# A change to a kernel

A Trainium2 kernel in raw Bass. Each change is traced through the code before it is run; then its result is given, and at the end why.

## The inputs

From the reference program:

~~~python
D_MODEL = 1024
BATCH = 1
SEQ = 512
DEPTH = 2
N_A_LAYERS = DEPTH // 2
N_B_LAYERS = DEPTH - N_A_LAYERS
D_SSM = D_MODEL
SSM_GROUP = 16
N_GROUPS = D_SSM // SSM_GROUP
STATE = 64
N_HEADS = 16
HEAD_DIM = 64
D_ATT = N_HEADS * HEAD_DIM
D_FF = 2816
CONV_W = 3
Q_BLOCK = 128
EPS = 1e-6
DT_MIN = 1e-3
DT_MAX = 1e-1
CTX_LEN = 256
GRID_W = 64
ROPE_BASE = 10000.0
GQA_HEADS = 8
GQA_KV_HEADS = 2
GQA_HEAD_DIM = 64
MLA_HEADS = 8
MLA_Q_RANK = 256
MLA_KV_RANK = 128
MLA_NOPE_DIM = 64
MLA_ROPE_DIM = 32
MLA_V_DIM = 64
ATTN_WIDTH = GQA_HEADS * GQA_HEAD_DIM + MLA_HEADS * MLA_V_DIM
ATTN_SPLITS = (GQA_HEADS * GQA_HEAD_DIM, GQA_KV_HEADS * GQA_HEAD_DIM, GQA_KV_HEADS * GQA_HEAD_DIM,
               MLA_Q_RANK, MLA_KV_RANK, MLA_ROPE_DIM, ATTN_WIDTH)
ATTN_IN = (GQA_HEADS + 2 * GQA_KV_HEADS) * GQA_HEAD_DIM + MLA_Q_RANK + MLA_KV_RANK + MLA_ROPE_DIM + ATTN_WIDTH
HY_WIDTH = D_MODEL
HY_ORDER = 2
HY_SHORT = 3
HY_BANDS = 16
HY_EMB = 1 + 2 * HY_BANDS
HY_FFN = 64
def setup_inputs(seed=0):
    out = dict(first_inputs(seed))
    for name, value in second_inputs(seed + 1).items():
        if name != "x":
            out[name + "_2"] = value
    return out
def setup_inputs(seed=0):
    import zlib
    import numpy as np
    out = dict(_drawn_inputs(seed))
    spreads = {}
    factors = {'norm_mix': 5.403,
     'norm_ffn': 2.794,
     'norm_kv': 5.363,
     'norm_final': 2.871,
     'ssm_a_re': 8.0,
     'ssm_b_re': 3.208,
     'ssm_b_im': 3.172,
     'ssm_c_re': 3.218,
     'ssm_c_im': 3.164,
     'ffn_conv_b': 8.0,
     'ctx_2': 3.129,
     'ada_b_2': 4.483,
     'norm_w_2': 4.952,
     'attn_q_norm_2': 8.0,
     'attn_k_norm_2': 8.0,
     'mla_q_norm_2': 8.0,
     'mla_kv_norm_2': 8.0,
     'hy_conv_b_2': 21.495,
     'hy_ffn_b1_2': 4.393,
     'hy_ffn_b2_2': 3.472,
     'hy_freq_2': 8.0}
    for name, (base, spread) in spreads.items():
        noise = np.random.default_rng([zlib.crc32(name.encode()), seed]).standard_normal(out[name].shape)
        drawn = base * np.exp(spread * noise) if base else spread * noise
        out[name] = __import__('jax').numpy.asarray(drawn.astype(out[name].dtype))
    for name, factor in factors.items():
        out[name] = (out[name] * factor).astype(out[name].dtype)
    return out
~~~

## The kernel

This version passes the check below. Parts that the changes do not touch are left out, as marked.

~~~python
from contextlib import ExitStack
import numpy as np
import concourse.bass as bass
from concourse import mybir
ALU = mybir.AluOpType
ACT = mybir.ActivationFunctionType
AX = mybir.AxisListType
F32 = mybir.dt.float32
F32R = mybir.dt.float32r
P = 128
D = 1024
KT = D // P
# ... lines 13 to 24 left out
PANEL = 8 * 256
SLOTS = 4
# ... lines 27 to 38 left out
for _name, _w in (("mix0", 8), ("mix1", 8), ("ffn0", 8), ("ffn1", 8), ("kv", 8), ("final", 8), ("nw0", 8),
# ... lines 40 to 44 left out
NCOLS = _n
MATS = {n: i for i, n in enumerate(("ident", "ones", "negtri", "negones", "blk", "rope", "later"))}
def build(nc, A, out):
    ctx = ExitStack()
    with ctx:
# ... lines 50 to 53 left out
        X = sb("X", KT * L)[:, :].rearrange("p (k t) -> p k t", k=KT)
        mats = sb("mats", len(MATS) * P)
        cols = sb("cols", NCOLS)
# ... lines 57 to 62 left out
        with nc.sbuf_tensor("Hb", [P, KT * L], F32) as Hb, nc.sbuf_tensor("ring", [P, SLOTS * PANEL], F32) as ring, \
                nc.sbuf_tensor("big", [P, BIG], F32) as big:
            pass
        with nc.sbuf_tensor("h_hi", [P, KT * L], F32R) as h_hi, nc.sbuf_tensor("raw", [P, 4 * HALF], F32) as raw, \
                nc.sbuf_tensor("h_lo", [P, KT * L], F32R) as h_lo, nc.sbuf_tensor("f_hi", [P, FT * L], F32R) as f_hi, \
                nc.sbuf_tensor("f_lo", [P, FT * L], F32R) as f_lo, nc.sbuf_tensor("w_hi", [P, 2 * HALF], F32R) as w_hi, \
                nc.sbuf_tensor("w_lo", [P, 2 * HALF], F32R) as w_lo, \
                nc.sbuf_tensor("ffn_buf", [P, BIG - 2 * FT * L - 4 * HALF], F32) as ffn_buf:
            pass
        with nc.sbuf_tensor("fore", [P, KT * L + SLOTS * PANEL + 26624], F32), \
                nc.sbuf_tensor("tail", [P, BIG - 26624], F32R) as tail:
            pass
        ctx.enter_context(nc.sbuf_tensor("rest", [P, KT * L + SLOTS * PANEL + BIG], F32))
        H = Hb[:, :].rearrange("p (k t) -> p k t", k=KT)
# ... lines 77 to 80 left out
        def col(n, i=0, r=P):
            return cols[0:r, COLS[n] + i:COLS[n] + i + 1]
        bank_full = [sem(f"bank_full{b}") for b in range(8)]
        bank_free = [sem(f"bank_free{b}") for b in range(8)]
        slot_full = [sem(f"slot_full{s}") for s in range(SLOTS)]
        raw_full = [sem(f"raw_full{s}") for s in range(4)]
        S = {n: sem(n) for n in (
            "consts_in", "x_in0", "x_in1", "x_in2", "x_in3", "ssm_in", "sq_ready", "sq_used", "h_ready", "x_ready",
            "dve_step", "act_step", "pool_step", "ssm_par_act", "ba_ready", "pw_ready", "hid_one", "d_in", "ada_in0",
            "ada_in1", "w_hi", "w_lo", "w_read", "h_raw", "yt_hi", "h_hi", "h_lo", "gate_hi", "ada_step",
            "ada_sums", "masks_ready", "ca_ready", "bbz_ready", "x_states", "k_diag", "t_zero", "t_in0", "t_in_pool0", "t_in1", "t_in_pool1", "t_in2", "t_in_pool2", "t_in3", "t_in_pool3",
            "conv_base", "silu_ready", "ln_ready", "sp_raw", "cum_done", "s_lat",
            "rn_ready", "ctx_ready", "lat_scaled", "x_normed", "sq_sum",
            "ks_hi", "ks_both", "qs_hi", "qs_both", "qs_last",
            "q_split", "k_split", "q_both0", "q_both1", "q_both2", "q_both3", "k_both",
            "w3_in", "conv_done", "lo_done", "k_rest", "q_low",
            "v_read",
# ... lines 98 to 104 stand in the diff
        freed, filled, last_release, tile = [0] * 8, [0] * 8, [None] * 8, {}
        turn = [0]
        def take(pe, key, bank=None, n=1, release=None):
            if bank is None:
                bank = turn[0] % 8
                turn[0] += 1
            for r in {last_release[b] for b in range(bank, bank + n)} - {None}:
                pe.wait_ge(*r)
            filled[bank] += 1
            if release is None:
                freed[bank] += 1
                release = (bank_free[bank], freed[bank])
            for b in range(bank, bank + n):
                last_release[b] = release
            assert key not in tile, key
            tile[key] = (bank, filled[bank], release)
            return psum[:, bank:bank + n, :] if n > 1 else psum[:, bank, :]
# ... lines 122 to 124 left out
        def full(key):
            return bank_full[tile[key][0]], tile[key][1]
        def free(key):
            return tile[key][2]
        def fills(ins, key):
            ins.then_inc(bank_full[tile[key][0]], 1)
# ... lines 131 to 133 left out
        loads, occupant, loaded, ring_turn = [], [[] for _ in range(SLOTS)], [0] * SLOTS, [0]
        def panel(pe, src, kts, width=256):
            s = ring_turn[0] % slots_used[0]
            ring_turn[0] += 1
            loads.append([src, ring[:, s * PANEL:s * PANEL + kts * width], slot_full[s], occupant[s]])
            loaded[s] += 16
            pe.wait_ge(slot_full[s], loaded[s])
            return s, ring[:, s * PANEL:s * PANEL + kts * width].rearrange("p (k n) -> p k n", k=kts)
        def panel_done(s, after):
            occupant[s] = [after]
# ... lines 144 to 155 left out
        def half_panel(pe, src, kts):
            n = len(half_read)
            half_width.append(kts * P)
            after = raw_after[n % 4] if n - half_first[0] < 4 else [(S["w_lo"], n - 3)]
            loads.append([src, raw[:, (n % 4) * HALF:(n % 4) * HALF + kts * P], raw_full[n % 4], after])
# ... lines 161 to 167 left out
        def leave_halves(h_read):
# ... lines 169 to 171 left out
            ring_turn[0] = 0
# ... lines 173 to 199 left out
        AP = ring[:, 3 * PANEL:3 * PANEL + 2048].rearrange("p (a j r g) -> p a j r g", a=2, j=SIZE, r=2)
# ... lines 201 to 203 left out
        BBZ = ring[:, 2 * PANEL:3 * PANEL].rearrange("p (r g h) -> p r g h", r=2, g=GH)
# ... lines 205 to 221 left out
        SM = small[:, :].rearrange("p (a g) -> p a g", g=32)
# ... lines 223 to 274 left out
        WT = [Hb[:, 0:ZW], Hb[:, ZW:2 * ZW], Hb[:, 2 * ZW:3 * ZW], ring[:, 2 * PANEL:2 * PANEL + ZW]]
# ... lines 276 to 334 left out
        def norm_src(name):
# ... lines 336 to 349 left out
            return [X[:, k, :] for k in range(KT)], L, "ones", D
        R_RELEASE = {"final": ("x_normed", 8), "nw0": ("lat_scaled", 8), "ctx": ("ctx_ready", 8),
                     "final2": ("out_done", 8)}
        WIDE_NORMS = ("mix0", "ffn0", "kv", "ffn1", "ctx", "nw0", "nw1", "final2")
        SUMMED = {"ffn0": 8, "kv": 16, "ffn1": 24, "nw0": 40, "nw1": 58, "final2": 66}
        def sq_of(name, k):
            if name in ("mix0", "ffn0", "ffn1"):
# ... lines 357 to 384 left out
        def _(pe):
            n_sq = [0]
            nh = [0]
            def keep_clock(n, bank=None):
                b = turn[0] % 8 if bank is None else bank
# ... lines 390 to 393 left out
            def sum_product(o, w, v, first, last):
                for j in range(4):
                    i = pe.matmul(o[32 * j:32 * j + 32, 0:P], w, v[:, j * P:(j + 1) * P], start=first, stop=last,
                                  skip_group_check=True)
                return i
            def sums_before(name):
                o = take(pe, ("norm", name))
# ... lines 401 to 405 left out
            def sums_last(name):
# ... lines 407 to 409 left out
                fills(sum_product(ps(("norm", name)), w, sq_of(name, KT - 1), False, True), ("norm", name))
            def factor(name):
                def mid(t):
# ... lines 413 to 415 left out
                    if t == 1:
                        if name == "kv":
                            o = take(pe, ("rc", name))
                            pe.wait_ge(S["rn_ready"], WIDE_NORMS.index(name) + 1)
                            fills(pe.transpose(o[:, 0:P], rows_of(name), mat("ident")), ("rc", name))
                        spread(name)
                return mid
            def norm(name):
                src, n, m, _ = norm_src(name)
                o = take(pe, ("norm", name))
                for k in range(len(src)):
                    pe.wait_ge(S["sq_ready"], n_sq[0] + 1)
                    n_sq[0] += 1
                    if name in WIDE_NORMS:
                        for j in range(n // P):
                            i = pe.matmul(o[32 * j:32 * j + 32, 0:P], mat("ones")[:, 0:32],
                                          sq_of(name, k)[:, j * P:(j + 1) * P], start=k == 0, stop=k == len(src) - 1, skip_group_check=True)
                    else:
                        i = pe.matmul(o[:, 0:n], mat(m), sq[:, (k % 4) * L:(k % 4) * L + n], start=k == 0,
                                      stop=k == len(src) - 1)
                    if k < len(src) - 1 and name != "ctx":
                        i.then_inc(S["sq_used"], 1)
                fills(i, ("norm", name))
                if name in WIDE_NORMS and name not in ("mix0", "ctx", "nw1"):
                    spread(name)
            def spread(name):
                key, r, n = ("rb", name), R_RELEASE.get(name), norm_src(name)[1]
                keep_clock(3 if name == "final2" else 0)
                o = take(pe, key, release=r and (S[r[0]], r[1]))
# ... lines 445 to 449 left out
                fills(i, key)
            def x_release(base, m):
                return None if base is None else (S["x_ready"], base + m + 1)
            def lin(name, w, nb, src, kts=KT, wait=None, n=L, ms=2, x_base=None, beside=None):
                for p_ in range(nb):
                    s, wp = panel(pe, w[p_][:, :], kts)
                    for m in range(ms):
                        key = (name, ms * p_ + m)
                        o = take(pe, key, release=x_release(x_base, ms * p_ + m))
                        for k in range(kts):
                            if wait and p_ == 0 and m == 0:
                                wait(k)
                            i = pe.matmul(o[:, 0:n], wp[:, k, m * P:(m + 1) * P], src(k), start=k == 0,
                                          stop=k == kts - 1)
                        fills(i, key)
                        if beside:
                            beside(ms * p_ + m)
# ... lines 467 to 488 stand in the diff
                        fills(pe.transpose(o[:, 0:P], rows_of("mix0"), mat("ident")), ("rb", "mix0"))
                panel_done(s, full(key))
            nh[0] += 8
            for t in range(8):
                key = ("U", t)
                if t == 0:
                    for nb in range(4):
                        for jt in range(2):
                            pe.wait_ge(*free(("u", nb, jt)))
                o = take(pe, key, bank=t % 4)
# ... lines 499 to 503 left out
                fills(i, key)
            for t in range(16):
# ... lines 506 to 508 left out
                o = take(pe, key)
# ... lines 510 to 512 left out
                fills(i, key)
            for t in range(8):
                key = ("V", t)
                o = take(pe, key)
# ... lines 517 to 528 left out
                fills(i, key)
            for t in range(8):
                key = ("K", t)
                o = take(pe, key)
# ... lines 533 to 539 left out
                fills(i, key)
            tiles = [take(pe, ("Y", t)) for t in range(8)]
            for q in range(2):
                for gh in range(2):
                    pe.wait_ge(S[f"t_in{2 * q + gh}"], 64)
                    pe.wait_ge(S[f"t_in_pool{2 * q + gh}"], 64)
                    for t in range(4 * q, 4 * q + 4):
                        for g_ in range(4):
                            pe.matmul(tiles[t][gh * 64:gh * 64 + 64, g_ * P:(g_ + 1) * P], U[:, gh * GH + 4 * t + g_, :],
                                      T[:, gh, q, :, 4 * (t % 4) + g_, :], start=g_ == 0, stop=False, skip_group_check=True)
            pe.wait_ge(S["x_states"], 1)
            for t in range(8):
                for g_ in range(4):
                    gi = 4 * t + g_
                    for gh in range(2):
                        h0 = gh * 64
                        for r, ca in enumerate((CAR, CAI)):
                            i = pe.matmul(tiles[t][h0:h0 + 64, g_ * P:(g_ + 1) * P], XST[h0:h0 + 64, 0:64, r, gi],
                                          ca[h0:h0 + 64, gi, 1:9, :].rearrange("p j h -> p (j h)"),
                                          start=False, stop=r == 1, skip_group_check=True)
                fills(i, ("Y", t))
            for m in range(8):
                key = ("YT", m)
                h0, ci = (m // 4) * 64, m % 4
                o = take(pe, key)
# ... lines 565 to 570 left out
                fills(i, key)
            def lin_split(key_of, w, tiles, hi_wait, lo_wait, beside=None, x_base=None, h=(HHI, HLO), mid=None, row_last=False):
                h_of, l_of = [(lambda k, v=v: v[k] if isinstance(v, list) else v[:, k, :]) for v in h]
                for t in range(tiles):
                    key = key_of(t)
                    o = take(pe, key, release=x_release(x_base, t))
# ... lines 577 to 588 left out
                    fills(i, key)
                    half_read.append(full(key))
# ... lines 591 to 599 left out
            lags_at.append(len(loads) + 4)
            lin_split(lambda t: ("glu", t), A["ssm_w_glu"], 16, lambda k: pe.wait_ge(S["yt_hi"], k + 1),
                      lambda k: pe.wait_ge(*free(("YT", k))))
            def ada_turn(j):
                key = ("ada", j)
                o = take(pe, key)
# ... lines 606 to 608 left out
                fills(i, key)
            def ffn(l):
# ... lines 611 to 613 left out
                lin_split(lambda t: (f"up{l}", t), A[f"ffn_w_up{l}"], 2 * FT, h_hi_wait(f"ffn{l}"), h_lo_wait(f"ffn{l}"), beside,
                          h=H_PARTS[f"ffn{l}"], mid=factor(f"ffn{l}"), row_last=True)
                for m in range(KT):
                    key = (f"down{l}", m)
                    o = take(pe, key, release=x_release(8 + 16 * l, m))
                    for kc in range(3):
                        kn = min(KT, FT - KT * kc)
                        hi, lo = half_panel(pe, A[f"ffn_w_down{l}"][m][:, kc * HALF:kc * HALF + kn * P], kn)
# ... lines 622 to 628 left out
                        if kc < 2:
                            i.then_inc(S["w_read"], 1)
                            half_read.append((S["w_read"], 16 * l + 2 * m + kc + 1))
                        else:
                            fills(i, key)
                            half_read.append(full(key))
                    for j in ADA_DOWN[m - 1] if l == 0 and m else ():
                        ada_turn(j)
                    if m == 3 and l:
                        norm("ctx")
# ... lines 639 to 641 left out
            lin_split(lambda t: ("k", t), A["kv_k"], 8, h_hi_wait("kv"), h_lo_wait("kv"), h=H_PARTS["kv"],
                      mid=factor("kv"), row_last=True, beside=lambda t: ada_turn(ADA_UP + 7) if t == 1 else None)
            for c in range(2):
                tiles = [take(pe, ("v", c, t)) for t in range(4)]
                for q in range(4):
                    hi, lo = half_panel(pe, A["kv_v"][4 * c + q][:, :], KT)
                    hi, lo = (w.rearrange("p k n -> p (k n)").rearrange("p (k n) -> p k n", k=2) for w in (hi, lo))
                    for t in range(4):
# ... lines 650 to 654 left out
                        if q == 3:
                            fills(i, ("v", c, t))
                    if q < 3:
                        i.then_inc(S["v_read"], 1)
                        half_read.append((S["v_read"], 3 * c + q + 1))
                    else:
                        half_read.append(full(("v", c, 3)))
            lin_split(lambda t: ("q", t), A["attn_w_q"], 8, h_hi_wait("mix1"), h_lo_wait("mix1"),
# ... lines 663 to 665 left out
            def scores(h):
# ... lines 667 to 677 left out
                for i in (1, 3, 2, 0):
                    if i == 1:
                        take(pe, ("zA", h), bank=3 * (h % 2) + 1, n=2)
                    if i == 0:
                        take(pe, ("zB", h), bank=3 * (h % 2))
                    pe.matmul(zblk(o, i), KS[:, h, i * P:(i + 1) * P], Q_TWICE[h][:, i * P:L], start=i != 3, stop=False,
                              skip_group_check=True)
                    pe.matmul(zblk(o, i), K_ALONE[h % 2][i], Q_LOW[h // 2][:, i * P:L], start=False, stop=False,
                              skip_group_check=True)
                    m = pe.matmul(zblk(o, i)[:, 0:P], masks[:, 0, :], masks[:, 1, :], start=False, stop=False,
                                  skip_group_check=True)
                    if i == 2:
                        fills(m, ("zA", h))
                fills(m, ("zB", h))
            def cumulate(h):
# ... lines 693 to 696 left out
                def tri(i, sp):
                    return pe.matmul(zblk(o, i), NEGTRI, sp[:, ZAT[i]:ZAT[i] + L - P * i], start=False, stop=True,
                                     skip_group_check=True)
                def later(i, sp):
                    for j in range(i + 1, 4):
                        m = pe.matmul(zblk(o, i, P * (j - i)), NEGONES, sp[:, ZAT[j]:ZAT[j] + L - P * j], start=False,
                                      stop=True, skip_group_check=True)
# ... lines 704 to 715 left out
                m = pe.matmul(zblk(o, 0), NEGTRI, SPL[:, 0:L], start=False, stop=True, skip_group_check=True)
                m.then_inc(S["cum_done"], 1)
            def values(t, late):
# ... lines 719 to 723 left out
                o = ps(key) if late else take(pe, key, bank=6 + t % 2)
# ... lines 725 to 728 left out
                for i in (1, 2, 3) if late else (0,):
                    for h in (2 * t, 2 * t + 1):
                        r = 64 * (h % 2)
                        m = pe.matmul(o[r:r + 64, i * P:L], VT[:, i, h * HD:(h + 1) * HD],
                                      WT[h % 4][:, ZAT[i]:ZAT[i] + L - P * i], start=i == 0, stop=i == 3,
                                      skip_group_check=True)
                if late:
                    fills(m, key)
# ... lines 737 to 745 left out
            lin_split(lambda t: ("wo", t), A["attn_w_o"], 8, o_wait, o_wait, x_base=16, h=(LATE_HI, LATE_LO))
# ... lines 747 to 749 left out
            ring_turn[0] = 2
            kv_s, kvp = panel(pe, A["in_kv"][0][:, :], KT)
            ckv_s, ckvp = panel(pe, A["in_ckv"][0][:, :], KT, width=192)
            lat = lambda k: HA[:, k, LC:LA]
            ctx_k = lambda k: XC[:, k, :]
            def keys(what, seg, src, n):
                wp, c0, c1, r0 = {"ka": (kvp, 0, P, 0), "ckv": (ckvp, 0, P, 0), "kpe": (ckvp, P, 192, 64)}[what]
                o = take(pe, (what, seg))
                for k in range(KT):
                    i = pe.matmul(o[r0:r0 + c1 - c0, 0:n], wp[:, k, c0:c1], src(k), start=k == 0, stop=k == KT - 1)
                fills(i, (what, seg))
            def token_values(seg, src, n):
                o = take(pe, ("va", seg))
# ... lines 763 to 766 left out
                fills(i, ("va", seg))
# ... lines 768 to 779 left out
            norm(SMALL_NORMS[0])
            token_values(1, lat, L)
            norm(SMALL_NORMS[1])
            panel_done(kv_s, full(("va", 1)))
            lat_hi, lat_lo = (lambda k: pe.wait_ge(S["lat_hi"], k + 1)), (lambda k: pe.wait_ge(S["lat_lo"], k + 1))
            lin_split(lambda t: ("cq", t), A["in_cq"], 2, lat_hi, lat_lo, beside=lambda m: norm(SMALL_NORMS[2]) if m else None,
# ... lines 786 to 788 left out
            norm(SMALL_NORMS[3])
            keys("kpe", 1, lat, L)
            panel_done(ckv_s, full(("kpe", 1)))
            lin_split(lambda t: ("qa", t), A["in_q"], 4, lat_hi, lat_lo,
                      beside=lambda m: norm(SMALL_NORMS[4 + m // 2]) if m % 2 == 0 else None, h=(LAT_HI, LAT_LO))
            lin_split(lambda t: ("gate", t), A["in_gate"], 8, lat_hi, lat_lo,
                      beside=lambda m: norm(SMALL_NORMS[6 + m]) if m < 3 else None, h=(LAT_HI, LAT_LO))
# ... lines 796 to 798 left out
            for t in (4, 0, 1, 2, 3):
                key = ("rot", t)
                o = take(pe, key, bank=t)
                fills(pe.matmul(o, mat("rope"), QA[:, t, :] if t < 4 else KA2[:, LC:LA], start=True, stop=True), key)
            s, wp = panel(pe, A["mla_w_uq"][0][:, :], 2, width=1024)
            def queries(key, c, bank):
                o = take(pe, key, bank=bank)
                for k in range(2):
                    i = pe.matmul(o, wp[:, k, c * P:(c + 1) * P], CQ[:, k, :], start=k == 0, stop=k == 1)
                fills(i, key)
            for t in range(4):
                queries(("qm", t), t, bank=(5, 6, 7, 0)[t])
            for g in range(2):
                queries(("qpe", g), 4 + g, bank=(5, 7)[g])
                queries(("qturn", g), 6 + g, bank=(6, 4)[g])
            panel_done(s, full(("qturn", 1)))
            s, wp = panel(pe, A["mla_w_ukv"][0][:, :], 1, width=1024)
            for t in range(4):
                for seg, (a, b) in enumerate(((0, LC), (LC, LA))):
                    key = ("km", t, seg)
                    o = take(pe, key, bank=seg + 2 * (t % 2))
                    fills(pe.matmul(o[:, 0:b - a], wp[:, 0, t * P:(t + 1) * P], CKV[:, a:b], start=True, stop=True), key)
            for t in range(6):
                key = ("vm", t)
                o = take(pe, key, bank=t % 4)
                fills(pe.matmul(o, CKV[:, t * P:(t + 1) * P], wp[:, 0, 512:1024], start=True, stop=True), key)
            panel_done(s, full(key))
            def sm_scores(n):
                h, qt = sm_head(n)
                key = ("s", n)
                o = take(pe, key, bank=2 * (n % 2), n=2)
# ... lines 830 to 835 left out
                if n == 32:
                    pe.wait_ge(S["q_pe_in"], 128)
# ... lines 838 to 841 left out
                    pe.wait_ge(S["km_ready"], 8)
# ... lines 843 to 850 left out
                fills(i, key)
            def sm_turn(n):
                for c in range(2):
                    key = ("pt", n, c)
                    o = take(pe, key, bank=4 + c)
# ... lines 856 to 860 left out
                    fills(i, key)
            def sm_values(p_):
                t, q = p_ // 4, p_ % 2
                key = ("o2", p_ // 2)
                if q == 0:
                    take(pe, key, bank=6 + (p_ // 2) % 2)
# ... lines 867 to 874 left out
                for m in range(6):
                    for a in range(2):
                        h = 2 * t + a
                        v = VA[:, m, a * 64:a * 64 + 64] if h < 8 else VM[:, m, (h - 8) * 64:(h - 7) * 64]
                        pe.matmul(o[64 * a:64 * a + 64, q * P:(q + 1) * P], v, PT[(2 * p_ + a) % 4][:, m, :],
                                  start=m == 0, stop=m == 5, skip_group_check=True)
                for a in range(2):
                    pe.wait_ge(S["diag"], 2 * p_ + a + 1)
                    i = pe.matmul(o[64 * a:64 * a + 64, (2 + q) * P:(3 + q) * P], mat("ones")[:, 0:64],
                                  DIAG[:, (2 * p_ + a) % 8, :], start=True, stop=True, skip_group_check=True)
                if q:
                    fills(i, key)
# ... lines 887 to 895 left out
            def hidden(m):
# ... lines 897 to 899 left out
                o = take(pe, ("hid", i_))
                pe.wait_ge(*((S["hid_ready"], 1) if i_ else (S["hid_in"], 32)))
                w, h = (small[0:64, 64:128], HID[0][0:64, :]) if i_ else (small[0:33, 0:64], EMB[0:33, :])
                fills(pe.matmul(o[0:64, :], w, h, start=True, stop=True), ("hid", i_))
            enter_halves([full(("s", 39))])
            lin_split(lambda t: ("wo2", t), A["attn_w_out"], 8, lambda k: pe.wait_ge(S["g_hi"], k + 1),
                      lambda k: pe.wait_ge(S["g_lo"], k + 1), beside=hidden, x_base=32, h=H_PARTS["wo2"])
            leave_halves(full(("wo2", 7)))
            pe.wait_ge(S["hid_ready"], 2)
# ... lines 909 to 911 left out
            def filter_norm(u):
                key = ("nrm", u)
                o = take(pe, key)
                pe.wait_ge(S["abs_sum"], u + 1)
                for c in range(4):
                    i = pe.matmul(o[:, c:c + 1], FSUM[u % 2][:, c * P:(c + 1) * P], mat("ones")[:, 0:1], start=True, stop=True)
                fills(i, key)
            def filters(u):
                for d, t in FILTERS:
                    key = ("f", u, d, t)
                    o = take(pe, key)
# ... lines 923 to 926 left out
                    fills(i, key)
# ... lines 928 to 933 left out
            for u in range(4):
                if u < 3:
                    filters(u + 1)
                for f in range(2):
                    for a, (tab, par) in enumerate(((FWDC, 0), (FWDC, 1), (FWDS, 0), (FWDS, 1))):
                        key = ("fs", u, f, a)
                        o = take(pe, key)
# ... lines 941 to 945 left out
                        fills(i, key)
                if u < 3:
                    filter_norm(u)
            def z_turn(o_, hf):
                for t in range(4):
                    key = ("zt", o_, hf, t)
                    o = take(pe, key)
# ... lines 953 to 958 left out
                    fills(i, key)
            def z_spectrum(o_, hf, f):
                u = 4 * o_ + 2 * hf + f
                for a, (tab, par) in enumerate(((FWDC, 0), (FWDC, 1), (FWDS, 0), (FWDS, 1))):
                    key = ("sp", u, a)
                    o = take(pe, key)
# ... lines 965 to 969 left out
                    fills(i, key)
            def z_back(o_, hf):
                keys = [("y", o_, 4 * hf + c) for c in range(4)]
                for f in range(2):
                    for c in range(4):
                        if f == 0:
                            take(pe, keys[c])
# ... lines 977 to 979 left out
                        for par in range(2):
                            for q, tab in enumerate((INVC, INVS)):
                                i = pe.matmul(o[:, par * 256:par * 256 + 256], YW[:, f, 2 * q + par, c * P:(c + 1) * P],
                                              tab[:, f, par * 256:par * 256 + 256], start=f == 0 and q == 0 and par == 0,
                                              stop=f == 1 and q == 1, skip_group_check=True)
                        if f:
                            fills(i, keys[c])
            def convolve(t):
                if t == 1:
                    filter_norm(3)
                if t in SPEC_LOAD_AT:
                    u = SPEC_LOAD_AT[t]
                    loads.append([spec[u // 4, (u // 2) % 2, u % 2], SPEC, S["spec_in"],
# ... lines 993 to 1001 left out
            spectra_at.append(len(loads) + 4)
            lin_split(lambda t: (f"z{t // 8}" if t < 24 else "zg", t % 8), A["hy_in"], 32, h_hi_wait("nw1"), h_lo_wait("nw1"),
                      beside=convolve)
            lin_split(lambda t: ("wo3", t), A["hy_w_out"], 8, lambda k: pe.wait_ge(S["z_hi"], k + 1),
                      lambda k: pe.wait_ge(S["z_lo"], k + 1), x_base=40, h=H_PARTS["wo3"], row_last=True)
            sums_before("final2")
            keep_clock(2)
            sums_last("final2")
            spread("final2")
        @block.sync
        def _(sp):
# ... lines 1013 to 1025 stand in the diff
                if n == lags_at[0]:
                    sp.wait_ge(S["t_zero"], 1)
                    for q in range(2):
                        sp.wait_ge(S["k_diag"], 2 + q)
                        for hf in range(2):
                            for j in range(0, CH, 2):
                                put(T[16 * j:16 * j + 16, hf, q, j:CH, :, :], KA[16 * hf:16 * hf + 16, q, 0:CH - j, :, :],
                                    f"t_in{2 * q + hf}")
                if n == spectra_at[0]:
                    for u in range(8):
                        sp.wait_ge(S["spec_used"], u + 1)
                        put(spec[u // 4, (u // 2) % 2, u % 2], SPO[:, :], "spec_out")
# ... lines 1038 to 1040 left out
            for i in range(4):
                sp.wait_ge(S["out_done"], 2 * i + 2)
                put(out[:, 2 * i:2 * i + 2, :], X[:, 2 * i:2 * i + 2, :], "result_out")
            sp.wait_ge(S["result_out"], 64)
        @block.scalar
        def _(act):
# ... lines 1047 to 1053 left out
            def norm(name, ready=None, then=None, mid=None):
                src, n, _, d = norm_src(name)
                if name in WIDE_NORMS:
                    act.preload_act_table_set("sqrt_and_others")
                if name in WIDE_NORMS[2:]:
                    act.wait_ge(*full(("rb", WIDE_NORMS[WIDE_NORMS.index(name) - 2])))
                for k, s in enumerate(src):
                    if ready:
                        ready(k)
                    if k >= 4:
                        act.wait_ge(S["sq_used"], n_used[0] + k - 3)
                    act.activation(sq[:, (k % 4) * L:(k % 4) * L + n], s, ACT.Square).then_inc(S["sq_ready"], 1)
                n_used[0] += len(src) - 1
                if then is not None:
                    split_hi(then)
                if mid is not None:
                    split_hi(mid)
                act.wait_ge(*full(("norm", name)))
                if name in WIDE_NORMS:
                    dst = rows_of(name)
                    o = ps(("norm", name))[0:n // 4, 0:P]
                else:
                    dst, o = rms[:, 0:n], ps(("norm", name))[:, 0:n]
                frees(act.activation(dst, o, ACT.Sqrt, bias=eps[0:o.shape[0], :], scale=1.0 / d), ("norm", name))
                if then is not None:
                    split_hi(then + 1)
# ... lines 1080 to 1097 left out
            def gained(name, k):
                act.activation(H_PARTS[name][0][:, k, :], X[:, k, :], ACT.Copy, scale=col(name, k)).then_inc(S["h_hi"], 1)
            def row(name, k):
# ... lines 1101 to 1105 left out
                act.activation(sq_of(name, k), X[:, k, :], ACT.Square).then_inc(S["sq_ready"], 1)
            def root(name):
                if name not in ("nw0", "nw1", "final2"):
                    act.preload_act_table_set("sqrt_and_others")
                act.wait_ge(*full(("norm", name)))
                frees(act.activation(rows_of(name), ps(("norm", name))[:, 0:P], ACT.Sqrt,
                                     bias=col("eps") if name == "nw0" else eps, scale=1.0 / D), ("norm", name))
# ... lines 1113 to 1117 left out
            def context_root():
                act.wait_ge(*full(("norm", "ctx")))
                frees(act.activation(rows_of("ctx"), ps(("norm", "ctx"))[0:LC // 4, 0:P], ACT.Sqrt,
                                     bias=eps[0:LC // 4, :], scale=1.0 / D), ("norm", "ctx"))
            act.wait_ge(S["ssm_in"], 16)
            act.activation(SM[:, 3, :], SM[:, 2, :], ACT.Exp).then_inc(S["ssm_par_act"], 1)
            def square_mix0(k):
                act.wait_ge(S[f"x_in{k // 2}"], 16)
                act.activation(sq_of("mix0", k).rearrange("p (t m) -> p m t", t=4),
                               X[:, k, :].rearrange("p (m t) -> p m t", t=4), ACT.Square).then_inc(S["sq_ready"], 1)
# ... lines 1128 to 1137 left out
            act.wait_ge(*full(("norm", "mix0")))
            frees(act.activation(rows_of("mix0"), ps(("norm", "mix0"))[:, 0:P], ACT.Sqrt, bias=eps, scale=1.0 / D),
                  ("norm", "mix0"))
            act.wait_ge(S["cols_in"], 16)
            act.activation(small[:, 616:632], cols[:, COLS["c"]:COLS["c"] + 16], ACT.Silu).then_inc(S["s_lat"], 1)
            for nb in range(4):
                for jt in range(2):
                    key = ("u", nb, jt)
                    act.wait_ge(*full(key))
                    if nb == 0 and jt == 0:
                        act.wait_ge(*free(("rb", "mix0")))
                    for jj in range(2):
                        v = ps(key)[:, jj * 256:jj * 256 + 256].rearrange("p (g h) -> p g h", g=16)
                        i = act.activation(UTM[:, 16 * nb:16 * nb + 16, 2 * jt + jj, :], v, ACT.Copy,
                                           scale=R4[:, 2 * jt + jj:2 * jt + jj + 1])
                        if jj:
# ... lines 1154 to 1330 left out
            def small_root(i):
# ... lines 1332 to 1335 left out
                act.wait_ge(*full(("norm", name)))
                frees(act.activation(rms[:, 0:n], ps(("norm", name))[:, 0:n], ACT.Sqrt, bias=eps, scale=1.0 / d),
                      ("norm", name))
# ... lines 1339 to 1381 left out
            def sm_exp(n):
                act.wait_ge(S["neg_max"], n + 1)
# ... lines 1384 to 1394 left out
            def gated_hi(t):
                act.wait_ge(*free(("o2", 2 * t + 1)))
                if t == 0:
                    act.wait_ge(S["km_ready"], 8)
                    act.wait_ge(S["q_split"], 16)
                    act.wait_ge(S["q_pe_in"], 128)
# ... lines 1401 to 1411 left out
            def hidden(i):
                act.wait_ge(S["arg_ready"], 2 + i)
                act.activation(HID[i][0:64, :], ARG[0:64, :], ACT.Sin).then_inc(S["hid_ready"], 1)
# ... lines 1415 to 1421 left out
            act.wait_ge(S["hid_ready"], 2)
# ... lines 1423 to 1431 left out
            for u in range(4):
# ... lines 1433 to 1435 left out
                for t in range(4):
                    n = 4 * u + t
                    for d in range(2):
                        act.wait_ge(*free(("f", u, d, t)))
                        if n >= 2:
                            act.wait_ge(*((S["larger"], n - 1) if d else (S["abs_used"], n - 1)))
                        act.activation((FAB, ODD_ABS)[d][t % 2], FE[u % 2][:, d, t, :], ACT.Abs).then_inc(S["absr"], 1)
# ... lines 1443 to 1500 left out
        def _(pool):
# ... lines 1502 to 1522 left out
            for hf in range(2):
                pool.dma_start(scr[16 * hf:16 * hf + 16, 0:GH], A["ssm_d"][:, hf * GH:(hf + 1) * GH]).then_inc(S["d_in"], 16)
# ... lines 1525 to 1551 left out
            def ada_load(j):
# ... lines 1553 to 1556 left out
                pool.dma_start(ada_weights(j), A[f"ada_w{j // 24}"][j % 24][:, :].rearrange("p (k n) -> p k n", k=KT)) \
# ... lines 1558 to 1604 left out
            for n in range(HALVES):
# ... lines 1606 to 1608 left out
                if n == 2 * FT + 5:
                    pool.wait_ge(*full(("up1", 2 * FT - 1)))
                    pool.dma_start(XC[:, :, :], A["ctx"][:, :, :]).then_inc(S["ctx_in"], 16)
            pool.wait_ge(S["x_ready"], 32)
            pool.wait_ge(*full(("norm", "nw0")))
            pool.dma_start(ROPE[:, :, :], A["rope"][:, :, :]).then_inc(S["rope_in"], 16)
# ... lines 1615 to 1629 left out
            for h in range(8):
                pool.tensor_copy(KM[64:96, h, :], KPE[64:96, :]).then_inc(S["km_ready"], 1)
            for g in range(2):
                pool.wait_ge(S["roped"], g + 1)
                for j in range(4):
                    pool.dma_start(QM[64:96, 4 * g + j, :], QPE[g][32 * j:32 * j + 32, :]).then_inc(S["q_pe_in"], 16)
            pool.dma_start(small[0:64, 0:128], A["hy_w12"][:, :]).then_inc(S["hid_in"], 16)
            pool.dma_start(EMB[0:33, :], A["emb"][:, :]).then_inc(S["hid_in"], 16)
# ... lines 1638 to 1642 left out
            pool.dma_start(W3[0:65, :], A["hy_w3"][:, :]).then_inc(S["w3_in"], 16)
            pool.dma_start(DEC[:, :, :], A["decay"][:, :, :]).then_inc(S["dec_in"], 16)
# ... lines 1645 to 1648 left out
            pool.dma_start(DFT[:, :], A["dft"][:, :]).then_inc(S["dft_in"], 16)
            for u in range(4):
# ... lines 1651 to 1655 left out
                for t in range(4):
# ... lines 1657 to 1659 left out
                    else:
                        pool.wait_ge(S["abs_used"], 4 * u + t)
                        i = pool.tensor_tensor(FSUM[u % 2], FSUM[u % 2], FAB[t % 2], ALU.add)
                    i.then_inc(S["abs_used"], 1)
                pool.wait_ge(S["abs_used"], 4 * u + 4)
                pool.sem_inc(S["abs_sum"], 1)
# ... lines 1666 to 1668 left out
        def _(dve):
# ... lines 1670 to 1676 left out
            def inv_rms(name):
                _, n, _, _ = norm_src(name)
                dve.wait_ge(*free(("norm", name)))
# ... lines 1680 to 1688 left out
            def norm(name, gain, dst, shift=None, sig="h_ready"):
                src, n, _, _ = norm_src(name)
                r = inv_rms(name)
                for k, s in enumerate(src):
                    if shift is None:
                        STT(dst(k), s, gain(k), r, ALU.mult, ALU.mult).then_inc(S[sig], 1)
                    else:
                        step(STT(dst(k), s, gain(k), r, ALU.mult, ALU.mult))
                        if k:
                            dve.wait_ge(S["dve_step"], steps[0] - 1)
                            TS(dst(k - 1), dst(k - 1), shift(k - 1), None, ALU.add).then_inc(S[sig], 1)
                if shift is not None:
                    own()
                    TS(dst(k), dst(k), shift(k), None, ALU.add).then_inc(S[sig], 1)
# ... lines 1703 to 1710 left out
            for q in range(2):
# ... lines 1712 to 1718 left out
                step(STT(rq, kq, -PI_HI, th, ALU.mult, ALU.add))
                own()
                step(STT(rq, kq, -PI_MID, rq, ALU.mult, ALU.add))
                own()
                step(STT(rq, kq, -PI_LO, rq, ALU.mult, ALU.add))
                own()
                if q:
                    step(TS(rq, rq, float(np.pi / 2), None, ALU.add))
                    own()
                i = TS(rq, rq, PI_SAFE, -PI_SAFE, ALU.min, ALU.max)
# ... lines 1729 to 1735 stand in the diff
                   col("mix0", k), None, ALU.mult).then_inc(S["h_ready"], 1)
            dve.wait_ge(S["ssm_par_act"], 3)
            step(dve.memset(PW[:, 0, 0, :], 1.0))
            step(dve.memset(PW[:, 1, 0, :], 0.0))
            step(TT(PW[:, 0, 1, :], mag, cs, ALU.mult))
            step(TT(PW[:, 1, 1, :], mag, sn, ALU.mult))
            own()
            def bc(v, a):
                return v.rearrange("p (a g) -> p a g", a=1).broadcast_to([P, a, 32])
            t1, t2 = PTMP[:, 0, :, :], PTMP[:, 1, :, :]
# ... lines 1746 to 1757 left out
            fr, fi, den, am1, ta, tb = (SM[:, 13 + q, :] for q in range(6))
# ... lines 1759 to 1768 left out
            step(TT(tb, am1, aim, ALU.mult))
            own()
            step(TT(fr, fr, ta, ALU.add))
            step(TT(fi, fi, tb, ALU.subtract))
# ... lines 1773 to 1787 left out
            dve.wait_ge(*free(("norm", "mix0")))
            dve.reciprocal(rows_of("mix0"), rows_of("mix0")).then_inc(S["rn_ready"], 1)
# ... lines 1790 to 1793 left out
            own()
            step(dve.tensor_copy(BB_PS[:, :, :, :], BB[:, :, :, :]))
            own()
            dve.wait_ge(*full(("rb", "mix0")))
            frees(dve.tensor_copy(R4, ps(("rb", "mix0"))[:, 0:P:32]), ("rb", "mix0"))
            step(TS(BB[:, 1, :, :], BB[:, 1, :, :], -1.0, None, ALU.mult))
            BAv = BA[:, :, :, :].rearrange("p r g (j h) -> p r g j h", j=CH)
            for j in range(CH):
                cmul((BAv[:, 0, :, j, :], BAv[:, 1, :, j, :]), BB_PS[:, 0, :, :], BB_PS[:, 1, :, :], PW[:, 0, 7 - j, :],
                     PW[:, 1, 7 - j, :], BTMP[:, 0, :, :], BTMP[:, 1, :, :])
# ... lines 1804 to 1809 stand in the diff
            dve.memset(ring[:, 2 * PANEL:3 * PANEL], 0.0).then_inc(S["bbz_ready"], 1)
            dve.wait_ge(S["bbz_ready"], 1)
            for hf in range(2):
                rr = slice(64 * hf, 64 * hf + 64)
                dve.tensor_copy(BBZ[rr, :, :, 16 * hf:16 * hf + 16].rearrange("p r g h -> p (r g) h"),
                                BB[rr, :, :, :].rearrange("p r g h -> p (r g) h")).then_inc(S["bbz_ready"], 1)
            for r_ in range(2):
                step(dve.tensor_copy(AP[:, r_, 0, 0, :], PW[:, r_, 8, :]))
            own()
            for w in (1, 2, 4, 8):
# ... lines 1820 to 1900 left out
            def rest(name, k):
                hi, lo = H_PARTS[name]
                dve.wait_ge(S["h_hi"], SPLIT_AT[name] + k + 1)
                STT(lo[:, k, :], X[:, k, :], col(name, k), hi[:, k, :].bitcast(F32), ALU.mult, ALU.subtract) \
                    .then_inc(S["h_lo"], 1)
            for m in range(8):
# ... lines 1907 to 1912 left out
                TT(X[:, m, :], X[:, m, :], t, ALU.add).then_inc(S["x_ready"], 1)
# ... lines 1914 to 1918 left out
            def add_x(name, gatecol=None, beside=None, factor=None, then=None, squares=None):
                for m in range(8):
# ... lines 1921 to 1926 left out
                    if factor:
# ... lines 1928 to 1931 left out
                        i = TT(X[:, m, :], DOWN_R, X[:, m, :], ALU.add)
                    elif gatecol is None:
                        i = TT(X[:, m, :], ps(key), X[:, m, :], ALU.add)
                    else:
                        i = STT(X[:, m, :], ps(key), gatecol(m), X[:, m, :], ALU.mult, ALU.add)
# ... lines 1937 to 1965 left out
            def ada_reduce(j):
# ... lines 1967 to 1969 left out
                frees(dve.tensor_reduce(av, ps(key)[:, 0:nv * P].rearrange("p (v n) -> p v n", v=nv), AX.X, ALU.add), key)
            def ada_finish():
                for j in range(48):
                    dve.wait_ge(*free(("ada", j)))
                for l in range(2):
                    n = 2 - l
                    av = ada[:, 48 * l:48 * l + 48].rearrange("p (m c) -> p m c", c=2)
                    bv = cols[:, COLS[f"adab{l}"]:COLS[f"adab{l}"] + 24].rearrange("p (m a) -> p m a", a=1) \
                        .broadcast_to([P, 24, n])
                    nv = cols[:, COLS[f"nw{l}"]:COLS[f"nw{l}"] + 8].rearrange("p (m a) -> p m a", a=1) \
# ... lines 1980 to 1986 left out
                fv = cols[:, COLS["final"]:COLS["final"] + 8]
# ... lines 1988 to 1998 left out
            def norm_split(name, gain, shift, ks, r):
# ... lines 2000 to 2003 left out
                for k in ks:
# ... lines 2005 to 2007 left out
                    step(STT(v, X[:, k, :], gain(k), r, ALU.mult, ALU.mult))
# ... lines 2009 to 2019 left out
            def ffn(l):
# ... lines 2021 to 2058 left out
                def finish(m):
# ... lines 2060 to 2063 left out
                    if m == 5:
                        dve.wait_ge(*free(("norm", "ctx")))
# ... lines 2066 to 2146 left out
            dve.wait_ge(*free(("norm", "nw0")))
            dve.reciprocal(rows_of("nw0"), rows_of("nw0")).then_inc(S["rn_ready"], 1)
            dve.wait_ge(*full(("rb", "nw0")))
            for k in range(KT):
                STT(HA[:, k, LC:LA], X[:, k, :], adac(0, 1, k), ps(("rb", "nw0")), ALU.mult, ALU.mult) \
# ... lines 2152 to 2167 left out
            dve.wait_ge(S["rope_in"], 16)
# ... lines 2169 to 2186 left out
            def rope_queries(g):
# ... lines 2188 to 2194 left out
                TT(QPE[g], QPE[g], turned, ALU.add).then_inc(S["roped"], 1)
# ... lines 2196 to 2202 left out
            def sm_max(n):
# ... lines 2204 to 2209 left out
                TS(small[:, 576 + n % 4:577 + n % 4], mx, -sm_scale(n), None, ALU.mult).then_inc(S["neg_max"], 1)
# ... lines 2211 to 2269 left out
            def hidden(m):
# ... lines 2271 to 2279 left out
                if m == 7:
                    dve.memset(EMB[0:65, 0:2 * P], 0.0).then_inc(S["first_ready"], 1)
                    dve.wait_ge(S["first_ready"], 1)
                    dve.wait_ge(S["hid_ready"], 2)
# ... lines 2284 to 2289 left out
            dve.wait_ge(S["dec_in"], 16)
# ... lines 2291 to 2301 left out
            def decay(u):
                def largest(t):
                    n = 4 * u + t
                    dve.wait_ge(S["absr"], 2 * n + 2)
                    TT(FAB[t % 2], FAB[t % 2], ODD_ABS[t % 2], ALU.max).then_inc(S["larger"], 1)
                if u >= 2:
                    dve.wait_ge(*full(("fs", u - 2, 1, 3)))
                    dve.wait_ge(S["absr"], 8 * (u - 1))
                for d, t in FILTERS:
# ... lines 2311 to 2313 left out
                    if (u, d, t) == (0, 1, 0):
                        dve.wait_ge(*free(("norm", "nw1")))
# ... lines 2316 to 2575 left out
~~~

## The check

Each version is built for the chip and then run in the instruction-level simulator with its race detector on. The run must end, and the outputs must be finite and agree with the reference within bounds. A version can fail by a data race, a semaphore race, a deadlock, NaN or inf, wrong values, a read of memory that it has not written, or a refusal by the build. The simulator fills memory that was never written with NaN and refuses most reads of bytes that still belong to an earlier tile.

## Change 1, to the kernel above

~~~diff
--- before.py
+++ after.py
@@ -98,7 +98,7 @@
             "neg_ready", "lat_hi", "lat_lo", "g_hi", "g_lo", "z_hi", "z_lo", "sp_hi", "sp_lo", "k_zeroed", "k_alone0", "k_alone1",
             "cols_in", "bc_in",
             "diag", "o2_part",
-            "rope_in", "roped", "q_pe_in", "km_ready", "neg_max", "hid_in", "hid_ready", "dec_in", "absr", "abs_used", "abs_sum",
+            "rope_in", "roped", "mix0_in", "q_pe_in", "km_ready", "neg_max", "hid_in", "hid_ready", "dec_in", "absr", "abs_used", "abs_sum",
             "evod", "spec_out", "spec_in", "spec_read", "spec_used", "yw", "cs_ready",
             "zs_ready", "z_ready", "gate2", "out_done", "ctx_in", "dft_in", "result_out", "kpe_ready", "qkv_ready",
             "arg_ready", "w3_mixed", "first_ready", "larger")}
@@ -467,22 +467,39 @@
                     panel_done(s, full(key))
             def h_wait(k):
                 pe.wait_ge(S["h_ready"], nh[0] + k + 1)
-            for nb in range(4):
+            halves_in = [ring[:, 4 * 256 * i:4 * 256 * (i + 1)] for i in range(2)]
+            for i in range(2):
+                loads.append([A["ssm_w_in"][0][:, 4 * 256 * i:4 * 256 * (i + 1)], halves_in[i], slot_full[0], []])
+            loaded[0] += 32
+            ring_turn[0] += 1
+            first = [take(pe, ("u", 0, jt), bank=2 + jt) for jt in range(2)]
+            for i in range(2):
+                pe.wait_ge(slot_full[0], 16 * (i + 1))
+                wp = halves_in[i].rearrange("p (k n) -> p k n", k=4)
+                for q in range(2):
+                    for tb in range(4):
+                        for k in (4 * i + 2 * q, 4 * i + 2 * q + 1):
+                            if tb == 0:
+                                h_wait(k)
+                            m = pe.matmul(first[tb // 2][:, (tb % 2) * 256:(tb % 2) * 256 + 256], H[:, k, tb * P:(tb + 1) * P],
+                                          wp[:, k % 4, :], start=k == 0 and tb % 2 == 0, stop=k == KT - 1,
+                                          skip_group_check=True)
+                        if k == KT - 1 and tb % 2:
+                            fills(m, ("u", 0, tb // 2))
+            panel_done(0, full(("u", 0, 1)))
+            pe.wait_ge(S["consts_in"], 16)
+            norm("mix0")
+            for nb in range(1, 4):
                 s, wp = panel(pe, A["ssm_w_in"][nb][:, :], KT)
                 for jt in range(2):
                     key = ("u", nb, jt)
                     o = take(pe, key, bank=(2 + 2 * nb + jt) % 4)
                     for jj in range(2):
                         for k in range(KT):
-                            if nb == 0 and jt == 0 and jj == 0:
-                                h_wait(k)
                             t0 = (2 * jt + jj) * P
                             i = pe.matmul(o[:, jj * 256:jj * 256 + 256], H[:, k, t0:t0 + P], wp[:, k, :],
                                           start=k == 0, stop=k == KT - 1)
                     fills(i, key)
-                    if nb == 0 and jt == 0:
-                        pe.wait_ge(S["consts_in"], 16)
-                        norm("mix0")
                     if (nb, jt) == (1, 0):
                         o = take(pe, ("rb", "mix0"), bank=1)
                         pe.wait_ge(S["rn_ready"], 1)
@@ -1013,13 +1030,15 @@
             def put(dst, src, s):
                 sp.dma_start(dst, src).then_inc(S[s], 16)
             put(SM[:, 0:3, :], A["ssm_a"][:, :, :], "ssm_in")
-            put(cols[:, :], A["cols"][:, :], "cols_in")
-            for i in range(2):
-                put(X[:, 2 * i:2 * i + 2, :], A["x"][:, 2 * i:2 * i + 2, :], f"x_in{i}")
+            put(cols[:, 0:KT], A["cols"][:, 0:KT], "mix0_in")
+            put(X[:, 0:2, :], A["x"][:, 0:2, :], "x_in0")
             for n, (src, dst, landed, after) in enumerate(loads):
                 if n == 1:
+                    put(X[:, 2:4, :], A["x"][:, 2:4, :], "x_in1")
+                if n == 2:
                     for i in range(2, 4):
                         put(X[:, 2 * i:2 * i + 2, :], A["x"][:, 2 * i:2 * i + 2, :], f"x_in{i}")
+                    put(cols[:, KT:NCOLS], A["cols"][:, KT:NCOLS], "cols_in")
                     put(BRAW[:, :, :, :], A["ssm_b"][:, :, :, :], "bc_in")
                     put(CC[:, :, :, :], A["ssm_c"][:, :, :, :], "bc_in")
                     put(mats[:, :], A["mats"][:, :], "consts_in")
@@ -1729,7 +1748,7 @@
                 step(i)
             own()
             dve.sem_inc(S["arg_ready"], 1)
-            dve.wait_ge(S["cols_in"], 16)
+            dve.wait_ge(S["mix0_in"], 16)
             for k in range(KT):
                 dve.wait_ge(S[f"x_in{k // 2}"], 16)
                 TS(H[:, k, :].rearrange("p (t m) -> p t m", t=4), X[:, k, :].rearrange("p (m t) -> p t m", t=4),
@@ -1804,6 +1823,7 @@
                 own()
             dve.sem_inc(S["ba_ready"], 1)
             dve.wait_ge(S["consts_in"], 16)
+            dve.wait_ge(S["cols_in"], 16)
             dve.tensor_copy(masks[:, 0, :], mat("ident")).then_inc(S["masks_ready"], 1)
             dve.tensor_copy(masks[:, 1, :], mat("later")).then_inc(S["masks_ready"], 1)
             dve.wait_ge(*full(("u", 3, 1)))
~~~

### Trace

**Step 1. The diff in order.**
- Hunk 1 adds the semaphore name `mix0_in` to `S`.
- Hunk 2, on TensorE, loads the first `ssm_w_in` panel as two halves into ring slot 0 (`halves_in`, 1024 columns each). Both signal `slot_full[0]`. It opens `("u",0,0)` and `("u",0,1)` together in PSUM banks 2 and 3, with a new loop order and new start flags. It moves `norm("mix0")` and the `consts_in` wait after both tiles, and the old loop now starts at `nb = 1`.
- Hunk 3, on the sync queue, loads `cols[:, 0:KT]` under `mix0_in` and the rest of `cols` later under `cols_in`. `x_in1` moves to `n == 1` and the larger group to `n == 2`.
- Hunk 4 makes the DVE wait on `mix0_in` before the `H` writes.
- Hunk 5 adds a DVE wait on `cols_in` before the `masks` copies.

**Step 2. The name and the column split.** `mix0_in` is written once, by `put(cols[:, 0:KT], ..., "mix0_in")`, which gives 16, and is waited on at 16. `KT = 1024 // 128 = 8`. The name list begins with `("mix0", 8)`, so `col("mix0", k)` for k = 0..7 lies in columns 0..7, if no entry is made before that loop in the lines left out. The H loop reads only those eight columns, and its wait covers them. ScalarE's Silu reads `cols[:, COLS["c"]...]` after its own `act.wait_ge(S["cols_in"], 16)`, which stays. The DVE's later readers come after the hunk 5 wait. Some DVE lines between hunks 4 and 5 are left out; the printed ones (`PW`, `BB`, `SM`, `BA`, `rows_of`) do not read `cols`. This place closes on the printed lines.

**Step 3. Sync order.** Before the loop: `ssm_a`, `mix0_in`, `x_in0`. Trip n = 0 issues half 0. Trip n = 1 issues `x_in1`, then half 1. Trip n = 2 issues x2, x3, the rest of `cols`, `ssm_b`, `ssm_c`, `mats`, then the `nb = 1` panel in slot 1, whose occupant list is empty. Can any wait stop the queue before `consts_in` is issued? The first two `loads` entries carry `[]`, so there is nothing for them to wait on. TensorE needs `x_in2` and `x_in3` for k = 4..7, and these are issued without dependence on TensorE. No cycle appears.

**Step 4. H and the new loop.** `h_wait(k)` waits for `nh[0] + k + 1` at `tb == 0`, once per k: i = 0, q = 0 gives k = 0, 1; i = 0, q = 1 gives 2, 3; i = 1 gives 4, 5 and then 6, 7. Every H tile is therefore waited for before tb = 1..3 reuse it. `wp[:, k % 4, :]` picks rows 0..3 of half i, and half i holds k = 4i..4i+3, so the indices agree. Each half is [128, 1024], viewed as k = 4, n = 256. Two halves fill 2048 columns, exactly one `PANEL`.

**Step 5. PSUM accumulation with two column groups per bank.** `first[tb // 2][:, (tb % 2) * 256:...]` puts tb = 0, 1 in bank 2 and tb = 2, 3 in bank 3. Start is `k == 0 and tb % 2 == 0`. In bank 2: tb = 0, k = 0 clears the bank's bits and overwrites columns 0..255; tb = 0, k = 1 adds; tb = 1, k = 0 has no start. Does that last one add to stale data? The Trainium skill's PSUM page says a `first_mm` matmul clears the bits of the whole 2 KiB bank, and a later matmul without it overwrites where bits are clear. Columns 256..511 are clear, so k = 0 overwrites and k = 1 adds. The middle trip (i = 0, q = 1) adds everywhere, and so does the last (k = 6, 7). The start is issued only once per bank, so no partial sum is lost. Values stay right here.

**Step 6. Fills and bank turns.** `fills` fires at k = 7 with tb = 1 for jt 0 and tb = 3 for jt 1, each the last matmul into its bank. ScalarE may read bank 2 while bank 3 is written, which are different banks. `norm("mix0")` takes bank `turn[0] % 8` as before; the explicit banks 2 and 3 do not advance `turn`. For `nb = 1`, jt = 0 the bank is (2+2+0) % 4 = 0, and `take` waits for any last release of it. Squares come from ScalarE on `x_in` alone, so moving the norm later holds up only squares, which no earlier matmul needs.

**Step 7. Slot accounting.** `loaded[0] += 32` and `ring_turn[0] += 1` keep the next panel in slot 1. The next panel in slot 0 waits for 48, and `panel_done(0, ...)` sets `occupant[0]` to `full(("u",0,1))`. The totals agree.

**Step 8. Can the first wait on `slot_full[0]` be met by the wrong load?** The lines are
`loads.append([..., halves_in[i], slot_full[0], []])` for i = 0 and 1, and
`pe.wait_ge(slot_full[0], 16 * (i + 1))`.
For i = 0 TensorE waits for 16. The loop that issues the entries has some lines left out, but both entries name the same semaphore, and the `after` list of the second is empty, so no wait on half 0's arrival is requested between them. Between the two issues there is only `put(X[:, 2:4, :], ...)`. Both halves can therefore be in flight together.

The Trainium skill's DMA page says a DMA's semaphore counts up to 16 engines that finish independently, and that two DMAs in flight sharing one semaphore let a wait on the first's total pass through early increments of the second. A value of 16 may be, for example, 12 from half 0 and 4 from half 1. The same page says completion is not FIFO per issuing engine, so placing both on the sync queue does not close this. The printed early loads otherwise keep one semaphore per partially awaited transfer: `x_in0` to `x_in3` are four names for four X loads.

On passing early, TensorE reads `halves_in[0]`, k = 0..3, whose partitions may not have landed. Does `h_wait` order it? It orders only H after X and `mix0_in`, not the weight half. So nothing closes the suspicion: the 16 can be met by different increments.

**Step 9. The second wait.** For i = 1 the wait is 32, the full total of both, so half 1 and half 0 have both landed then. Only the wait for 16 is ambiguous, and it stands in the first trip of the new loop.

**Step 10. Weighing.** Column split, PSUM flags, bank order and queue order close on printed lines. The one fault is the wait for 16 with 32 in flight on `slot_full[0]`. It is a property of the program on every schedule, since no edge orders half 1's increments after that wait, even if the timing happens to land half 0 first and the values come out right. The data race on half 0's bytes is its consequence, and the semaphore's ambiguity is met first. The forecast is that the race detector will refuse this version with a semaphore race on `slot_full[0]`.

Verdict before the run: it fails with a semaphore race (chance of passing: 10 in 100).

### Result

The version failed with a semaphore race.

~~~text
SemaphoreRace: PE (I-53) waits for semaphore $116 slot_full0 >= 16, which can be met by SP (I-10907) (incremented it to 16) and also by SP (I-10909) (incremented it to 32): on hardware the wait may pass after either.
~~~

## Trying a fix

Step 8 found it: I-10907 and I-10909 are the two half loads, taking `slot_full0` to 16 and 32, and I-53 is TensorE's first wait, for 16. Each half needs its own semaphore; ordering half 1 behind half 0's arrival would also serve, but would end their overlap.

~~~diff
--- before.py
+++ after.py
@@ -97,5 +97,5 @@
             "v_read",
             "neg_ready", "lat_hi", "lat_lo", "g_hi", "g_lo", "z_hi", "z_lo", "sp_hi", "sp_lo", "k_zeroed", "k_alone0", "k_alone1",
-            "cols_in", "bc_in",
+            "cols_in", "bc_in", "half_in",
             "diag", "o2_part",
             "rope_in", "roped", "mix0_in", "q_pe_in", "km_ready", "neg_max", "hid_in", "hid_ready", "dec_in", "absr", "abs_used", "abs_sum",
@@ -470,10 +470,10 @@
             halves_in = [ring[:, 4 * 256 * i:4 * 256 * (i + 1)] for i in range(2)]
             for i in range(2):
-                loads.append([A["ssm_w_in"][0][:, 4 * 256 * i:4 * 256 * (i + 1)], halves_in[i], slot_full[0], []])
-            loaded[0] += 32
+                loads.append([A["ssm_w_in"][0][:, 4 * 256 * i:4 * 256 * (i + 1)], halves_in[i], (S["half_in"], slot_full[0])[i], []])
+            loaded[0] += 16
             ring_turn[0] += 1
             first = [take(pe, ("u", 0, jt), bank=2 + jt) for jt in range(2)]
             for i in range(2):
-                pe.wait_ge(slot_full[0], 16 * (i + 1))
+                pe.wait_ge((S["half_in"], slot_full[0])[i], 16)
                 wp = halves_in[i].rearrange("p (k n) -> p k n", k=4)
                 for q in range(2):
~~~

Half 0 alone raises `half_in` to 16 and half 1 alone raises `slot_full[0]` to 16, so neither wait has a rival increment. With `loaded[0]` at 16, the next panel in slot 0 waits for 32, and its load follows `full(("u", 0, 1))`. One more semaphore is needed; the printed names seem to leave room. A reader of `cols` in a left-out line before the moved `cols_in` wait could still show as a second fault. Chance of passing: 85 in 100.

The patched version passed the check.

The run confirms the separate counts: each half now has a semaphore that no other load raises before its wait for 16, so the patch cures the fault. The patched version was not run on a chip. It takes back nothing of the change and costs one more semaphore; both halves may still be in flight together. The feared second fault over `cols` did not show. No printed line shows another place to mend.

## Why change 1 failed

The deciding rule is in the message and the Trainium skill's DMA page: a wait for one load's total is sound only if a load that shares its semaphore cannot raise the count first. An increment that the wait does not count is safe when ordered after the wait, or after the increments that it counts.

In the kernel before the change, `panel` adds one load of 16 per use of a slot, and the slot's next load waits on `occupant[s]`, an event after TensorE has passed the earlier wait.

On a chip, the failing version could multiply by weights that had not landed. That chip case is not run.

The trace in hindsight. The trace's forecast was right, and step 8 decided it. The numbers of steps 4, 6 and 7 hold on a recount: two halves of 1024 columns fill the 2048 of `PANEL`, the nb = 1, jt = 0 bank is 0, and slot 0's next total was 48, which is 32 in the patched version. Step 6 is wrong that moving the norm later holds up the squares: ScalarE's Sqrt waits for `full(("norm", "mix0"))`, so it and the reciprocal after it are held up instead. The verdict did not rest on this. The patched version keeps the split `cols` load, the two column groups per bank and the moved `norm("mix0")`, so the check accepts them together; for a chip that settles nothing. Step 2 left open what the DVE lines not printed read of `cols`, and step 8 rested in part on sync lines left out.

To carry over. When a wait covers only the first of two loads, as when one load is split so that work can start on its first part, check whether both loads raise the same semaphore. If both can be in flight, a wait for the first load's total does not show that this load has landed.
